# Seven-product (Winograd-style) blocks in the MLP down projection for the first three hidden slices, with its factor, PSUM and weight-split plumbing

A Trainium2 kernel in Tile, reviewed for correctness before it was run.

## The reference

~~~python
import jax, jax.numpy as jnp
from jax import lax
import numpy as np
D_MODEL = 2048
BATCH = 1
SEQ = 256
DEPTH = 1
HEAD_DIM = 128
N_HEADS_MOBA = D_MODEL // (2 * HEAD_DIM)
N_HEADS_FOX = D_MODEL // (2 * HEAD_DIM)
MOBA_WIDTH = N_HEADS_MOBA * HEAD_DIM
FOX_WIDTH = N_HEADS_FOX * HEAD_DIM
MOBA_BLOCK = 256
MOBA_TOPK = 3
MOBA_Q_CHUNK = 64
FOX_Q_BLOCK = 128
D_FF = 4 * D_MODEL
RMS_EPS = 1e-6
IN_WIDTHS = (MOBA_WIDTH, MOBA_WIDTH, MOBA_WIDTH,
             FOX_WIDTH, FOX_WIDTH, FOX_WIDTH,
             N_HEADS_FOX,
             D_MODEL, D_MODEL)
D_IN = sum(IN_WIDTHS)
kernel_name = "moba_fox_gated_hybrid_layer"
def rms_norm(x, g):
    xf = x.astype(jnp.float32)
    y = xf * lax.rsqrt(jnp.mean(xf * xf, axis=-1, keepdims=True) + RMS_EPS)
    return (y * g.astype(jnp.float32)).astype(x.dtype)
def split_heads(t, n_heads):
    b, s, _ = t.shape
    return t.reshape(b, s, n_heads, HEAD_DIM).transpose(0, 2, 1, 3)
def merge_heads(t):
    b, h, s, d = t.shape
    return t.transpose(0, 2, 1, 3).reshape(b, s, h * d)
def to_chunks(a, c):
    a = a.reshape(a.shape[:2] + (a.shape[2] // c, c) + a.shape[3:])
    return jnp.moveaxis(a, 2, 0)
def from_chunks(a):
    a = jnp.moveaxis(a, 0, 2)
    return a.reshape(a.shape[:2] + (a.shape[2] * a.shape[3],) + a.shape[4:])
def alibi_slopes(n_heads):
    return jnp.exp2(-8.0 * jnp.arange(1, n_heads + 1, dtype=jnp.float32) / n_heads)
def moba_attention(q, k, v):
    b, h, s, d = q.shape
    s_pad = -(-s // MOBA_BLOCK) * MOBA_BLOCK
    pad = ((0, 0), (0, 0), (0, s_pad - s), (0, 0))
    q, k, v = jnp.pad(q, pad), jnp.pad(k, pad), jnp.pad(v, pad)
    nb = s_pad // MOBA_BLOCK
    n_sel = min(MOBA_TOPK, nb)
    scale = HEAD_DIM ** -0.5
    slopes = alibi_slopes(h)[None, :, None]
    kb = k.reshape(b, h, nb, MOBA_BLOCK, d)
    vb = v.reshape(b, h, nb, MOBA_BLOCK, d)
    kmean = jnp.mean(kb.astype(jnp.float32), axis=3)
    gate = jnp.einsum('bhtd,bhnd->bhtn', q.astype(jnp.float32), kmean)
    q_blk = jnp.arange(s_pad) // MOBA_BLOCK
    past = jnp.arange(nb)[None, :] < q_blk[:, None]
    gate = jnp.where(past, gate, -jnp.inf)
    top_vals, sel = lax.top_k(gate, n_sel)
    valid = jnp.isfinite(top_vals)
    bi = jnp.arange(b)[:, None, None, None]
    hi = jnp.arange(h)[None, :, None, None]
    blk_off = jnp.arange(MOBA_BLOCK)
    def chunk(args):
        ci, qc, selc, validc = args
        q_pos = ci * MOBA_Q_CHUNK + jnp.arange(MOBA_Q_CHUNK)
        own = (ci * MOBA_Q_CHUNK) // MOBA_BLOCK
        k_own = lax.dynamic_index_in_dim(kb, own, axis=2, keepdims=False)
        v_own = lax.dynamic_index_in_dim(vb, own, axis=2, keepdims=False)
        dist_own = (q_pos[:, None] - (own * MOBA_BLOCK + blk_off)[None, :])
        s_own = jnp.einsum('bhcd,bhsd->bhcs', qc, k_own).astype(jnp.float32) * scale
        s_own = s_own - slopes[..., None] * jnp.abs(dist_own).astype(jnp.float32)
        s_own = jnp.where(dist_own >= 0, s_own, -jnp.inf)
        k_sel = kb[bi, hi, selc]
        v_sel = vb[bi, hi, selc]
        s_sel = jnp.einsum('bhcd,bhcjsd->bhcjs', qc, k_sel).astype(jnp.float32) * scale
        sel_pos = selc[..., None] * MOBA_BLOCK + blk_off
        dist_sel = jnp.abs(q_pos[None, None, :, None, None] - sel_pos).astype(jnp.float32)
        s_sel = s_sel - slopes[..., None, None] * dist_sel
        s_sel = jnp.where(validc[..., None], s_sel, -jnp.inf)
        c, j = selc.shape[2], selc.shape[3]
        scores = jnp.concatenate([s_sel.reshape(b, h, c, j * MOBA_BLOCK), s_own], axis=-1)
        p = jax.nn.softmax(scores, axis=-1).astype(v.dtype)
        p_sel = p[..., :j * MOBA_BLOCK].reshape(b, h, c, j, MOBA_BLOCK)
        p_own = p[..., j * MOBA_BLOCK:]
        return (jnp.einsum('bhcjs,bhcjsd->bhcd', p_sel, v_sel)
                + jnp.einsum('bhcs,bhsd->bhcd', p_own, v_own))
    nc = s_pad // MOBA_Q_CHUNK
    out = lax.map(chunk, (jnp.arange(nc), to_chunks(q, MOBA_Q_CHUNK),
                          to_chunks(sel, MOBA_Q_CHUNK), to_chunks(valid, MOBA_Q_CHUNK)))
    return from_chunks(out)[:, :, :s]
def forgetting_attention(q, k, v, f_logit, b_forget):
    b, h, s, d = q.shape
    scale = HEAD_DIM ** -0.5
    log_f = jax.nn.log_sigmoid(f_logit.astype(jnp.float32) + b_forget.astype(jnp.float32))
    c = jnp.cumsum(log_f, axis=1).transpose(0, 2, 1)
    key_pos = jnp.arange(s)
    def chunk(args):
        ci, qc, cq = args
        sc = jnp.einsum('bhcd,bhsd->bhcs', qc, k).astype(jnp.float32) * scale
        sc = sc + cq[..., None] - c[:, :, None, :]
        q_pos = ci * FOX_Q_BLOCK + jnp.arange(FOX_Q_BLOCK)
        sc = jnp.where(q_pos[:, None] >= key_pos[None, :], sc, -jnp.inf)
        p = jax.nn.softmax(sc, axis=-1).astype(v.dtype)
        return jnp.einsum('bhcs,bhsd->bhcd', p, v)
    nc = s // FOX_Q_BLOCK
    cq = c.reshape(b, h, nc, FOX_Q_BLOCK).transpose(2, 0, 1, 3)
    out = lax.map(chunk, (jnp.arange(nc), to_chunks(q, FOX_Q_BLOCK), cq))
    return from_chunks(out)
def setup_inputs(seed: int = 0) -> dict:
    key = jax.random.key(seed)
    ks = jax.random.split(key, 11)
    f32 = jnp.float32
    def normal(k, shape, scale):
        return jax.random.normal(k, shape, f32) * scale
    return {
        "x": normal(ks[0], (BATCH, SEQ, D_MODEL), 1.0),
        "norm_mix_g": 1.0 + normal(ks[1], (D_MODEL,), 0.02),
        "w_in": normal(ks[2], (D_MODEL, D_IN), D_MODEL ** -0.5),
        "b_forget": 2.0 + normal(ks[3], (N_HEADS_FOX,), 0.5),
        "w_proj_a": normal(ks[4], (MOBA_WIDTH, D_MODEL), MOBA_WIDTH ** -0.5),
        "w_proj_b": normal(ks[5], (FOX_WIDTH, D_MODEL), FOX_WIDTH ** -0.5),
        "w_out": normal(ks[6], (D_MODEL, D_MODEL), D_MODEL ** -0.5),
        "norm_mlp_g": 1.0 + normal(ks[7], (D_MODEL,), 0.02),
        "w_up": normal(ks[8], (D_MODEL, D_FF), D_MODEL ** -0.5),
        "w_down": normal(ks[9], (D_FF, D_MODEL), D_FF ** -0.5),
        "norm_final_g": 1.0 + normal(ks[10], (D_MODEL,), 0.02),
    }
def reference(x, norm_mix_g, w_in, b_forget, w_proj_a, w_proj_b, w_out,
              norm_mlp_g, w_up, w_down, norm_final_g):
    split_idx = list(np.cumsum(IN_WIDTHS)[:-1])
    for _ in range(DEPTH):
        hn = rms_norm(x, norm_mix_g)
        z = hn @ w_in
        q_a, k_a, v_a, q_b, k_b, v_b, f_logit, g_a, g_b = jnp.split(z, split_idx, axis=-1)
        a = moba_attention(split_heads(q_a, N_HEADS_MOBA), split_heads(k_a, N_HEADS_MOBA),
                           split_heads(v_a, N_HEADS_MOBA))
        bfx = forgetting_attention(split_heads(q_b, N_HEADS_FOX), split_heads(k_b, N_HEADS_FOX),
                                   split_heads(v_b, N_HEADS_FOX), f_logit, b_forget)
        a = merge_heads(a) @ w_proj_a
        bfx = merge_heads(bfx) @ w_proj_b
        merged = jax.nn.sigmoid(g_a) * a + jax.nn.sigmoid(g_b) * bfx
        x = x + merged @ w_out
        hm = rms_norm(x, norm_mlp_g)
        x = x + jnp.square(jax.nn.relu(hm @ w_up)) @ w_down
    return rms_norm(x, norm_final_g)
_drawn_inputs = setup_inputs
def setup_inputs(seed=0):
    import zlib
    import numpy as np
    out = dict(_drawn_inputs(seed))
    spreads = {}
    factors = {'norm_mix_g': 5.752, 'norm_mlp_g': 3.209, 'norm_final_g': 2.87}
    for name, (base, spread) in spreads.items():
        noise = np.random.default_rng([zlib.crc32(name.encode()), seed]).standard_normal(out[name].shape)
        drawn = base * np.exp(spread * noise) if base else spread * noise
        out[name] = __import__('jax').numpy.asarray(drawn.astype(out[name].dtype))
    for name, factor in factors.items():
        out[name] = (out[name] * factor).astype(out[name].dtype)
    return out
~~~

## The kernel before

This version passed the check below.

~~~python
from contextlib import ExitStack
import concourse.bass as bass
import concourse.tile as tile
from concourse import mybir
from concourse._compat import with_exitstack
FT = mybir.dt.float32
FR = mybir.dt.float32r
AF = mybir.ActivationFunctionType
OP = mybir.AluOpType
AX = mybir.AxisListType
D = 2048
S = 256
NT = 2
HD = 128
NH = 8
W = NH * HD
DFF = 4 * D
KT = D // 128
KP = KT // 2
EPS = 1e-6
SCALE = HD ** -0.5
NEG = -1.0e37
C_QA, C_KA, C_VA, C_QB, C_KB, C_VB, C_F = (i * W for i in range(7))
C_G = C_F + NH
RAW_BUFS = 3
HI_SLOTS = 12
LO_SLOTS = 10
WARM = 8
GN = 1024
SEVEN_X = (0, 2, 4, 6)
SEVEN_X1 = (0, 2, 4, 6)
A21, A11, A22, A12, S3, S1, S2, S4 = range(8)
D1, D2 = 4, 5
class Factors:
    def __init__(self, seven):
        self.count = [8 if j in seven else 6 for j in range(KP)]
        self.skip = [int(j in seven) for j in range(KP)]
        self.off = [sum(self.count[:j]) - sum(self.skip[:j + 1]) for j in range(KP)]
        self.total = sum(self.count) - sum(self.skip)
FX, FX1 = Factors(SEVEN_X), Factors(SEVEN_X1)
SIZE = max(FX.total, FX1.total)
FINAL = (((0, 512, "s"), (512, 512, "s"), (1024, 512, "s"), (1536, 512, "s")),
         ((0, 384, "s"), (768, 640, "v"), (384, 384, "s"), (1408, 640, "v")))
FF = 16
BANKS = (("P1", "P7"), ("P6", "P2"), ("P3", "P1"), ("P4", "P5"))
@with_exitstack
def hybrid_layer(ctx: ExitStack, tc, x, xt, gcols, w_in, w_f, b_forget, w_proj_a, w_proj_b, w_out,
                 w_up, w_down, norm_final_g, out):
    nc = tc.nc
    const = ctx.enter_context(tc.tile_pool(name="const", bufs=1))
    big = ctx.enter_context(tc.tile_pool(name="big", bufs=1))
    pair = ctx.enter_context(tc.tile_pool(name="pair", bufs=9))
    rows = ctx.enter_context(tc.tile_pool(name="rows", bufs=3))
    wraw = ctx.enter_context(tc.tile_pool(name="wraw", bufs=RAW_BUFS))
    work = ctx.enter_context(tc.tile_pool(name="work", bufs=2))
    psum = ctx.enter_context(tc.tile_pool(name="psum", bufs=1, space=bass.MemoryType.PSUM))
    ctx.enter_context(tc.manual_schedule())
    chunks = []
    raw = {}
    split = {}
    const.tile([128, 224], FT, name="pad")
    his = const.tile([128, HI_SLOTS, 512], FR, name="his")
    los = const.tile([128, LO_SLOTS, 512], FR, name="los")
    def add_chunk(kind, src, k0, c0):
        nk, ncol = (4, 512) if kind == "N" else (2, GN)
        chunks.append((kind, src[k0 * 128:(k0 + nk) * 128, c0:c0 + ncol].rearrange("(k p) c -> p k c", p=128)))
    def load(q):
        if q < len(chunks):
            raw[q] = wraw.tile([128, 4, 512], FT, name="raw")
            kind, ap = chunks[q]
            t = raw[q] if kind == "N" else raw[q].rearrange("p (k h) c -> p k (h c)", k=2)
            nc.sync.dma_start(out=t, in_=ap)
    def segments(pos, n, slots):
        res, i = [], 0
        while i < n:
            m = min(n - i, slots - (pos + i) % slots)
            res.append(((pos + i) % slots, i, m))
            i += m
        return res
    R, T = 0, 1
    PIECES = {"W": ((("B11",), R, slice(1, 2)), (("B22", "B21"), R, slice(2, 4)),
                    (("T3", "T2"), T, slice(1, 3)), (("T1", "T4"), T, slice(0, 4, 3))),
              "S": ((("B12", "B11"), R, slice(0, 2)), (("B22", "B21"), R, slice(2, 4))),
              "N": (((0, 1), R, slice(0, 2)), ((2, 3), R, slice(2, 4)))}
    PIECES["P"] = PIECES["S"]
    sums = {}
    live = []
    used = set()
    acts, dves = [], []
    taken = [0, 0, 0]
    added = set()
    closing = []
    def queue_pieces():
        for q, (kind, _) in enumerate(chunks):
            for i, piece in enumerate(PIECES[kind]):
                acts.append((q, i))
                dves.append((q, i))
    def source(q, i):
        names, where, sl = PIECES[chunks[q][0]][i]
        return names, (sums if where else raw)[q][:, sl]
    def emit_high(q, i):
        names, src = source(q, i)
        segs = segments(taken[0], len(names), HI_SLOTS)
        hi = [his[:, s + j] for s, _, m in segs for j in range(m)]
        for s, j, m in segs:
            nc.scalar.activation(his[:, s:s + m], src[:, j:j + m], AF.Copy)
        for n, h in zip(names, hi):
            split[q, n] = h, None
        taken[0] += len(names)
    def emit_low(q, i):
        names, src = source(q, i)
        for j, n in enumerate(names):
            s = (taken[1] + j) % LO_SLOTS
            split[q, n] = split[q, n][0], los[:, s]
            live.append((q, n))
        h0 = taken[1] % HI_SLOTS
        for s, j, m in segments(taken[1], len(names), LO_SLOTS):
            for h, jj, mm in segments(taken[1] + j, m, HI_SLOTS):
                nc.vector.tensor_tensor(los[:, s + jj:s + jj + mm], src[:, j + jj:j + jj + mm],
                                        his[:, h:h + mm].bitcast(FT), OP.subtract)
        taken[1] += len(names)
        if i == len(PIECES[chunks[q][0]]) - 1 or (chunks[q][0] == "W" and i == 1):
            if q in raw:
                del raw[q]
                load(q + RAW_BUFS)
            sums.pop(q, None) if i == 3 else None
    def emit_sums(q):
        r = raw[q]
        t = sums[q] = work.tile([128, 4, 512], FT, name="sum", bufs=1)
        nc.vector.tensor_tensor(t[:, 0:2], r[:, 1:3], r[:, 0:1].to_broadcast([128, 2, 512]), OP.add)
        nc.vector.tensor_tensor(t[:, 2], t[:, 0], r[:, 2], OP.add)
        nc.vector.tensor_tensor(t[:, 3], t[:, 2], r[:, 3], OP.add)
    def pump(*freed):
        used.update(freed)
        while live and live[0] in used:
            used.remove(live.pop(0))
            taken[2] += 1
        go = True
        while go:
            go = False
            if acts:
                q, i = acts[0]
                names, where, _ = PIECES[chunks[q][0]][i]
                if taken[0] + len(names) - taken[2] <= HI_SLOTS and q in (sums if where else raw):
                    emit_high(q, i)
                    acts.pop(0)
                    go = True
            if dves:
                q, i = dves[0]
                names, where, _ = PIECES[chunks[q][0]][i]
                n = len(names)
                if taken[1] + n - taken[2] <= LO_SLOTS and taken[1] + n <= taken[0]:
                    emit_low(q, i)
                    dves.pop(0)
                    go = True
                else:
                    c = q + (i == len(PIECES[chunks[q][0]]) - 1)
                    if not sums and not closing and c in raw and c not in added and chunks[c][0] == "W":
                        emit_sums(c)
                        added.add(c)
                        go = True
    plan = []
    def add_group(what, src, c0, first=False, seven=SEVEN_X):
        q = len(chunks)
        for j in range(KP):
            add_chunk("P" if first else "W" if j in seven else "S", src, 2 * j, c0)
        plan.append(("group", what, q, first))
    def add_block(what, src, n, k0, nk, banks):
        q = len(chunks)
        for k in range(k0, k0 + nk, 4):
            add_chunk("N", src, k, n * 512)
        plan.append(("block", what, q, nk // 4, banks))
    def add_proj(c):
        for i, (what, src) in enumerate((("pa", w_proj_a), ("pb", w_proj_b))):
            for n in (2 * c, 2 * c + 1):
                add_block((what, n), src, n, 0, NH, BANKS[2 * i + n % 2])
    for i, c0 in enumerate((C_QA, C_KA, C_VA, C_QB, C_KB, C_VB)):
        add_group(("qkv"[i % 3], i // 3), w_in, c0, i == 0)
    for c in range(2):
        for m in range(2):
            add_group(("g", m, c), w_in, C_G + m * D + c * GN)
        add_proj(c)
    for n in range(4):
        add_block(("o", n), w_out, n, 0, KT, BANKS[n])
    for f0 in range(0, DFF // 128, FF):
        for f in range(f0, f0 + FF, GN // 128):
            add_group(("up", f), w_up, f * 128, seven=SEVEN_X1)
        q = len(chunks)
        for k, n in ((0, 0), (0, 1), (8, 0), (8, 1), (0, 2), (8, 2), (0, 3), (8, 3)):
            for kk in (0, 4):
                add_chunk("N", w_down, f0 + k + kk, n * 512)
        plan.append(("down", f0, q))
    def tmp():
        return work.tile([128, 512], FT, name="tmp", bufs=5)
    xraw = [rows.tile([128, KP, S], FT, name="row") for _ in range(2)]
    raw[0] = wraw.tile([128, 4, 512], FT, name="raw")
    warm = tmp()[:, :128]
    nc.vector.memset(warm, 0.0)
    table = const.tile([128, 1], FT, name="table")
    nc.gpsimd.memset(table, 0.0)
    nc.scalar.activation(table, table, AF.Copy)
    pw = psum.tile([128, 512], FT, name="aux")
    for _ in range(WARM):
        nc.tensor.matmul(pw[:, :128], warm, warm, start=True, stop=True)
    def load_x(j):
        nc.sync.dma_start(out=xraw[j // 4][:, 2 * (j % 4):2 * (j % 4) + 2], in_=xt[:, 2 * j:2 * j + 2])
    gcol = const.tile([128, 2 * KT], FT, name="gcol")
    wf = tmp()[:, :KT * NH].rearrange("p (k h) -> p k h", k=KT)
    nc.scalar.dma_start(out=gcol, in_=gcols)
    nc.scalar.dma_start(out=wf, in_=w_f)
    load_x(0)
    for i in range(4):
        nc.sync.dma_start(out=raw[0][:, i], in_=chunks[0][1][:, i // 2, (i % 2) * 512:(i % 2 + 1) * 512])
        if i == 1:
            load_x(1)
    load(1)
    for j in range(2, 4):
        load_x(j)
    load(2)
    for j in range(4, KP):
        load_x(j)
    bB = const.tile([128, NT, NH], FT, name="bB")
    nc.scalar.dma_start(out=bB, in_=bass.AP(tensor=b_forget.tensor, offset=b_forget.offset,
                                            ap=[[0, 128], [0, NT], [1, NH]]))
    ident = const.tile([128, 128], FT, name="ident")
    nc.gpsimd.memset(ident, 0.0)
    nc.gpsimd.affine_select(out=ident, in_=ident, pattern=[[-1, 128]], compare_op=OP.not_equal,
                            fill=1.0, base=0, channel_multiplier=1)
    ones = const.tile([128, 128], FT, name="ones")
    nc.gpsimd.memset(ones, 1.0)
    tri = const.tile([128, 128], FT, name="tri")
    nc.gpsimd.affine_select(out=tri, in_=ones, pattern=[[1, 128]], compare_op=OP.is_ge,
                            fill=0.0, base=0, channel_multiplier=-1)
    expo = const.tile([128, NT], FT, name="expo")
    nc.gpsimd.memset(expo, -0.5)
    dist = const.tile([128, 384], FT, name="dist")
    mask = const.tile([128, 1, 128], FT, name="mask")
    nc.gpsimd.memset(mask, 0.0)
    for i in range(3):
        nc.gpsimd.iota(dist[:, i * 128:(i + 1) * 128], pattern=[[1, 128]],
                       base=-128 if i == 1 else 0, channel_multiplier=-1,
                       allow_small_or_imprecise_dtypes=True)
    for sl in (dist[:, :128], dist[:, 256:], mask[:, 0]):
        nc.gpsimd.affine_select(out=sl, in_=sl, pattern=[[-1, 128]], compare_op=OP.is_ge,
                                fill=NEG, base=0, channel_multiplier=1)
    tasks = []
    queue = []
    now = [0]
    def at(n, f, *a):
        tasks.append((n, f, a))
    def aux_at(n, f, *a):
        queue.append((n, f, a))
    def boundary():
        now[0] += 1
        due = [t for t in tasks if t[0] <= now[0]]
        tasks[:] = [t for t in tasks if t[0] > now[0]]
        for _, f, a in due:
            f(*a)
        ready = [t for t in queue if t[0] <= now[0]]
        if ready:
            t = min(ready, key=lambda t: t[0])
            queue.remove(t)
            t[1](*t[2])
    def aux_bank():
        return psum.tile([128, 512], FT, name="aux")
    def triple(p, a, w, first, last):
        (xh, xl), (wh, wl) = a, w
        n = p.shape[-1]
        for j, (l, r) in enumerate(((xh, wh), (xh, wl), (xl, wh))):
            nc.tensor.matmul(p, l, r[:, :n], start=first and j == 0, stop=last and j == 2)
    def bank(n):
        return psum.tile([128, 512], FT, name=n)
    EIGHT = (("B12", A21, "P5"), ("B12", D1, "P3"), ("B11", A11, "P2"), ("B11", A21, "P4"),
             ("B22", A22, "P5"), ("B22", D2, "P3"), ("B21", A12, "P2"), ("B21", A22, "P4"))
    LAST = (("B11", A11, "P2"), ("B11", A21, "P4"), ("B21", A12, "P2"), ("B21", A22, "P4"),
            ("B12", D1, "P3"), ("B22", D2, "P3"), ("B12", A21, "P5"), ("B22", A22, "P5"))
    FOUR = (("B12", A21, "P5"), ("B12", A11, "P3"), ("B11", A11, "P2"), ("B11", A21, "P4"),
            ("B22", A22, "P5"), ("B22", A12, "P3"), ("B21", A12, "P2"), ("B21", A22, "P4"))
    SEVEN_P = (("B11", A11, "P1"), ("B21", A12, "P2"), ("B22", S4, "P3"),
               ("T3", S3, "P7"), ("T2", S2, "P6"), ("T4", A22, "P4"), ("T1", S1, "P5"))
    def run_group(q, fa, lay, plain, beside=None):
        flat = []
        for j in range(KP):
            kind = chunks[q + j][0]
            table = {"P": FOUR, "S": LAST if j == KP - 1 else EIGHT, "W": SEVEN_P}[kind]
            half = 2 if kind == "W" else 3
            flat += [(j, w, i, p, m in (half, len(table) - 1)) for m, (w, i, p) in enumerate(table)]
        last = {s[3]: m for m, s in enumerate(flat)}
        last_use = {s[:2]: m for m, s in enumerate(flat)}
        b, done, c = {}, set(), None
        def ready(*names):
            if done.issuperset(names):
                done.difference_update(names)
                return True
        for m, (j, w, i, n, end) in enumerate(flat):
            first = n not in b
            if first:
                b[n] = bank(n)
            triple(b[n], factor(fa, lay, j, i), split[q + j, w], first, m == last[n])
            if m == last[n]:
                done.add(n)
            if last_use[j, w] == m:
                used.add((q + j, w))
            if plain:
                if end:
                    beside(j)
            else:
                if ready("P1", "P6", "P7"):
                    closing.append(q)
                    c = rows.tile([128, NT, 2, 512], FT, name="row")
                    nc.scalar.activation(c[:, 0, 1], b["P1"], AF.Copy)
                    nc.vector.tensor_tensor(c[:, 0, 0], b["P6"], c[:, 0, 1], OP.add)
                    nc.vector.tensor_tensor(c[:, 1, 0], b["P7"], c[:, 0, 0], OP.subtract)
                if ready("P2", "P4"):
                    nc.vector.tensor_tensor(c[:, 0, 1], c[:, 0, 1], b["P2"], OP.add)
                    nc.vector.tensor_tensor(c[:, 1, 1], b["P4"], c[:, 1, 0], OP.subtract)
                if ready("P3"):
                    nc.vector.tensor_tensor(c[:, 0, 0], b["P3"], c[:, 0, 0], OP.subtract)
                if ready("P5"):
                    p5 = b["P5"].rearrange("p (o c) -> p o c", o=1).to_broadcast([128, NT, 512])
                    nc.vector.tensor_tensor(c[:, :, 0], c[:, :, 0], p5, OP.add)
            if m < len(flat) - 1:
                if end:
                    boundary()
                pump()
        if plain:
            c = rows.tile([128, NT, 2, 512], FT, name="row")
            for tok, h, n in ((0, 1, "P2"), (1, 1, "P4"), (1, 0, "P5"), (0, 0, "P3")):
                nc.scalar.activation(c[:, tok, h], b[n], AF.Copy)
        closing.clear()
        return c.rearrange("p t h c -> p t (h c)")
    a21 = {}
    def factor(fa, lay, j, i):
        if i < lay.skip[j]:
            return a21[j]
        return fa[:, 0, lay.off[j] + i], fa[:, 1, lay.off[j] + i]
    def base_factors(f, fa, lay, j):
        o, i = lay.off[j], lay.skip[j]
        nc.scalar.activation(fa[:, 0, o + i:o + 4], f[:, i:4], AF.Copy)
        nc.vector.tensor_tensor(fa[:, 1, o + i:o + 4], f[:, i:4], fa[:, 0, o + i:o + 4].bitcast(FT), OP.subtract)
    def sum_factors(f, fa, lay, j):
        n, o = lay.count[j], lay.off[j]
        if n == 8:
            nc.vector.tensor_tensor(f[:, S3:S1 + 1], f[:, A21:A21 + 1].to_broadcast([128, 2, 128]),
                                    f[:, A11:A22 + 1], OP.subtract)
            nc.vector.tensor_tensor(f[:, S2], f[:, S1], f[:, A11], OP.subtract)
            nc.vector.tensor_tensor(f[:, S4], f[:, S2], f[:, A12], OP.add)
        else:
            nc.vector.tensor_tensor(f[:, D1:D2 + 1], f[:, A11:A12 + 1:2], f[:, A21:A22 + 1:2], OP.subtract)
        nc.scalar.activation(fa[:, 0, o + 4:o + n], f[:, 4:n], AF.Copy)
        nc.vector.tensor_tensor(fa[:, 1, o + 4:o + n], f[:, 4:n], fa[:, 0, o + 4:o + n].bitcast(FT), OP.subtract)
    def run_halves(q, act, outs, h0, h1, k0, nk, free=True):
        for h in range(h0, h1):
            for kk in range(2):
                k = k0 + 2 * (h - h0) + kk
                hi, lo = split[q + h // 2, 2 * (h % 2) + kk]
                for tok, c0, n, p in outs:
                    triple(p[:, :n], (act(k, 0, tok), act(k, 1, tok)),
                           (hi[:, c0:c0 + n], lo[:, c0:c0 + n]), k == 0, k == nk - 1)
                if free:
                    used.add((q + h // 2, 2 * (h % 2) + kk))
                if kk == 0:
                    pump()
            if h < h1 - 1:
                boundary()
                pump()
    def pair_act(tiles, i0=0):
        def act(k, s, tok):
            return tiles[i0 + k // 2][:, k % 2, s, tok * 128:(tok + 1) * 128]
        return act
    def whole(ps):
        return [(tok, 0, 512, ps[tok]) for tok in range(NT)]
    def sum_squares(src, acc):
        junk = tmp()
        nc.scalar.activation(junk, src, AF.Square, accum_out=acc)
    xT = big.tile([128, 2, SIZE, 128], FR, name="big")
    fx = {}
    first21 = pair.tile([128, 2, 4, 128], FR, name="pr")
    def x_base(j):
        f = fx[j] = pair.tile([128, 8, 128], FT, name="pr")
        for kk in range(2):
            k = 2 * j + kk
            nc.scalar.activation(f[:, 2 * kk:2 * kk + 2], xraw[j // 4][:, k % KP].rearrange("p (t c) -> p t c", t=2),
                                 AF.Copy, scale=gcol[:, k:k + 1])
        base_factors(f, xT, FX, j)
        if j in SEVEN_X:
            h, l = a21[j] = [first21[:, i, SEVEN_X.index(j)] for i in range(2)]
            nc.scalar.activation(h, f[:, A21], AF.Copy)
            nc.vector.tensor_tensor(l, f[:, A21], h.bitcast(FT), OP.subtract)
        if j == 3:
            xraw[0] = None
    def x_sums(j):
        sum_factors(fx.pop(j), xT, FX, j)
    ssq = const.tile([128, NT], FT, name="ssq")
    mean = const.tile([128, NT], FT, name="mean")
    rstd = const.tile([128, NT], FT, name="rstd")
    rstq = const.tile([128, NT], FT, name="rstq")
    xs = {}
    def x_load(tok):
        xs[tok] = rows.tile([128, D], FT, name="row")
        nc.sync.dma_start(out=xs[tok], in_=x[0, tok * 128:(tok + 1) * 128, :])
    def x_stats(tok):
        t = xs.pop(tok)
        nc.scalar.activation(t, t, AF.Square, accum_out=ssq[:, tok:tok + 1])
    def x_rstd():
        nc.vector.tensor_scalar(mean, ssq, 1.0 / D, EPS, op0=OP.mult, op1=OP.add)
        nc.gpsimd.tensor_tensor(rstd, mean, expo, op=OP.pow)
        nc.vector.tensor_scalar(rstq, rstd, SCALE, None, op0=OP.mult)
    queue_pieces()
    x_base(0)
    for i in range(2):
        acts.pop(0)
        dves.pop(0)
        names = PIECES["P"][i][0]
        for j, n in enumerate(names):
            m = 2 * i + j
            nc.scalar.activation(his[:, m], raw[0][:, m], AF.Copy)
            nc.vector.tensor_tensor(los[:, m], raw[0][:, m], his[:, m].bitcast(FT), OP.subtract)
            split[0, n] = his[:, m], los[:, m]
            live.append((0, n))
            taken[0] += 1
            taken[1] += 1
    del raw[0]
    load(RAW_BUFS)
    wfs = const.tile([128, KT, 2, NH], FR, name="wfs")
    nc.scalar.activation(wfs[:, :, 0], wf, AF.Copy)
    nc.vector.tensor_tensor(wfs[:, :, 1], wf, wfs[:, :, 0].bitcast(FT), OP.subtract)
    x_base(1)
    pump()
    for j in range(2, KP):
        at(2 * j - 3, x_base, j)
    for j in range(KP):
        at(2 * j + 2, x_sums, j)
    at(3, x_load, 0)
    at(7, x_load, 1)
    at(9, x_stats, 0)
    at(12, x_stats, 1)
    at(13, x_rstd)
    pf = aux_bank()
    half = [0]
    def forget_matmuls(j):
        half[0] += 1
        if half[0] % 2:
            return
        for kk, (a0, a1) in enumerate(((A11, A21), (A12, A22))):
            k = 2 * j + kk
            for tok, a in ((0, a0), (1, a1)):
                h, l = factor(xT, FX, j, a)
                nc.tensor.matmul(pf[:, 32 * tok:32 * tok + 16], h,
                                 wfs[:, k].rearrange("p s h -> p (s h)"), start=k == 0 and tok == 0, stop=False)
                nc.tensor.matmul(pf[:, 32 * tok + 16:32 * tok + 24], l, wfs[:, k, 0],
                                 start=False, stop=k == KT - 1 and tok == 1)
    state = {}
    heads = {}
    cum = const.tile([128, NT, 64], FT, name="cum")
    nc.gpsimd.memset(cum, 0.0)
    cumT = const.tile([64, S], FR, name="cumT")
    sel = const.tile([64, NH], FR, name="sel")
    nc.vector.tensor_tensor(sel, ident[:64, :NH], ident[:64, 32:32 + NH], OP.add)
    def forget():
        z = const.tile([128, NT, NH], FT, name="fz")
        e = const.tile([128, NT, NH], FT, name="fe")
        u = const.tile([128, NT, NH], FT, name="fu")
        l = const.tile([128, NT, NH], FT, name="fl")
        s = const.tile([128, NT, 24], FT, name="fs")
        nc.scalar.activation(s, pf[:, :64].rearrange("p (t c) -> p t c", t=NT)[:, :, :24], AF.Copy)
        nc.vector.tensor_tensor(e, s[:, :, 8:16], s[:, :, 16:24], OP.add)
        nc.vector.tensor_tensor(u, e, s[:, :, 0:8], OP.add)
        for tok in range(NT):
            nc.vector.scalar_tensor_tensor(z[:, tok], u[:, tok], rstd[:, tok:tok + 1], bB[:, tok],
                                           op0=OP.mult, op1=OP.add)
        nc.vector.scalar_tensor_tensor(e, z, -1.0, z, op0=OP.mult, op1=OP.min)
        nc.scalar.activation(e, e, AF.Exp)
        nc.vector.tensor_scalar(u, e, 1.0, None, op0=OP.add)
        nc.scalar.activation(l, u, AF.Ln)
        nc.vector.scalar_tensor_tensor(e, u, -1.0, e, op0=OP.add, op1=OP.subtract)
        nc.vector.reciprocal(u, u)
        nc.vector.tensor_tensor(e, e, u, OP.mult)
        nc.vector.tensor_tensor(l, l, e, OP.subtract)
        nc.vector.scalar_tensor_tensor(z, z, 0.0, l, op0=OP.min, op1=OP.subtract)
        state["logf"] = z
    def forget_cumsum():
        z = state["logf"]
        p0 = aux_bank()
        nc.tensor.matmul(p0[:, :NH], tri, z[:, 0], start=True, stop=True)
        nc.tensor.matmul(p0[:, NH:2 * NH], ones, z[:, 0], start=True, stop=False)
        nc.tensor.matmul(p0[:, NH:2 * NH], tri, z[:, 1], start=False, stop=True)
        for c in (0, 32):
            nc.scalar.activation(cum[:, :, c:c + NH], p0[:, :2 * NH].rearrange("p (t h) -> p t h", t=NT), AF.Copy)
    def forget_rows():
        p1 = aux_bank()
        for tok in range(NT):
            nc.tensor.transpose(p1[:64, tok * 128:(tok + 1) * 128], cum[:, tok], ident)
        nc.scalar.activation(cumT, p1[:64, :S], AF.Copy)
        lo = cumT[32:]
        nc.vector.tensor_tensor(lo, p1[32:64, :S], lo.bitcast(FT), OP.subtract)
    def fox_bias(h):
        p = aux_bank()
        nc.tensor.matmul(p[:, :S], sel[:, h:h + 1].to_broadcast([64, 128]), cumT, start=True, stop=True)
        nb = tmp()[:, :384]
        nc.scalar.activation(nb[:, :128], p[:, :128], AF.Copy, scale=-1.0)
        nc.scalar.activation(nb[:, 128:], p[:, :S], AF.Copy, scale=-1.0)
        ends = nb.rearrange("p (b c) -> p b c", b=3)[:, 0:3:2]
        nc.gpsimd.tensor_tensor(ends, ends, mask.to_broadcast([128, 2, 128]), op=OP.add)
        state["nb", h] = nb
    SL = ((0, slice(0, 128)), (1, slice(128, 384)))
    def att_scores(h):
        q, k = state.pop(("q", h)), state.pop(("k", h))
        p = aux_bank()
        nc.tensor.matmul(p[:, :128], q[:, :128], k[:, :128], start=True, stop=True)
        nc.tensor.matmul(p[:, 128:384], q[:, 128:], k, start=True, stop=True)
        t = tmp()[:, :384]
        nc.scalar.activation(t, p[:, :384], AF.Copy)
        if h < NH:
            nc.vector.scalar_tensor_tensor(t, dist, 2.0 ** (-8.0 * (h + 1) / NH), t,
                                           op0=OP.mult, op1=OP.add)
        else:
            nb = state.pop(("nb", h - NH))
            for tok, sl in SL:
                nc.vector.scalar_tensor_tensor(t[:, sl], t[:, sl], cum[:, tok, h - NH:h - NH + 1], nb[:, sl],
                                               op0=OP.add, op1=OP.add)
        st = work.tile([128, 6], FT, name="stat", bufs=4)
        for tok, sl in SL:
            nc.vector.tensor_reduce(st[:, tok:tok + 1], t[:, sl], axis=AX.X, op=OP.max, negate=True)
        state["prob", h] = t, st
        at(now[0] + 1, att_exp, h)
        at(now[0] + 2, att_norm, h)
    def att_exp(h):
        t, st = state["prob", h]
        for tok, sl in SL:
            nc.scalar.activation(t[:, sl], t[:, sl], AF.Exp, bias=st[:, tok:tok + 1],
                                 accum_out=st[:, 2 + tok:3 + tok])
    def att_norm(h):
        t, st = state["prob", h]
        nc.vector.reciprocal(st[:, 4:6], st[:, 2:4])
        for tok, sl in SL:
            nc.vector.tensor_scalar(t[:, sl], t[:, sl], st[:, 4 + tok:5 + tok], None, op0=OP.mult)
    def att_transpose(h):
        t, st = state.pop(("prob", h))
        p = aux_bank()
        for i in range(3):
            nc.tensor.transpose(p[:, i * 128:(i + 1) * 128], t[:, i * 128:(i + 1) * 128], ident)
        pt = tmp()[:, :384]
        nc.scalar.activation(pt, p[:, :384], AF.Copy)
        state["probT", h] = pt
    def att_values(j):
        v = state["v", 2 * j // NH]
        p = aux_bank()
        for i in range(2):
            h = 2 * j + i
            pt = state.pop(("probT", h))
            c = h % NH * HD
            sl = slice(c, c + HD)
            nc.tensor.matmul(p[:, i * S:(i + 1) * S], v[:, 0, sl], pt[:, :S], start=True, stop=False)
            nc.tensor.matmul(p[:, i * S + 128:(i + 1) * S], v[:, 1, sl], pt[:, S:], start=False, stop=True)
        o = heads[j] = pair.tile([128, 2, 2, S], FR, name="pr")
        t = tmp().rearrange("p (i s) -> p i s", i=2)
        nc.scalar.activation(t, p.rearrange("p (i s) -> p i s", i=2), AF.Copy)
        nc.scalar.activation(o[:, :, 0], t, AF.Copy)
        nc.vector.tensor_tensor(o[:, :, 1], t, o[:, :, 0].bitcast(FT), OP.subtract)
        if 2 * j % NH == NH - 2:
            del state["v", 2 * j // NH]
    def attention(n0, m):
        for j in range(NH // 2):
            h = m * NH + 2 * j
            n = n0 + 8 * j
            for i in range(2):
                if m:
                    aux_at(n + 2 * i - 1, fox_bias, h + i - NH)
                aux_at(n + 2 * i, att_scores, h + i)
                aux_at(n + 2 * i + 5, att_transpose, h + i)
            aux_at(n + 10, att_values, h // 2)
    def transposed_pair(src, i, order=(0, 1)):
        p = psum.tile([128, 2, S], FT, name="aux")
        for c in range(2):
            for s, tok in enumerate(order):
                nc.tensor.transpose(p[:, c, s * 128:(s + 1) * 128],
                                    src[:, tok, (i + c) * 128:(i + c + 1) * 128], ident)
        return p
    def qk_transpose(kind, h, c, i):
        p = transposed_pair(c, i)
        if kind == "q":
            state["qk", h] = pair.tile([128, 2, 2, S], FT, name="pr")
        qk = state["qk", h]
        m = 0 if kind == "q" else 1
        nc.scalar.activation(qk[:, :, m], p, AF.Copy)
        for j in range(2):
            state[kind, h + j] = qk[:, j, m]
        if kind == "k":
            del state["qk", h]
    const.tile([128, 256], FT, name="pad2")
    acc2 = const.tile([128, NT, 4], FT, name="acc2")
    inv2 = const.tile([128, NT], FT, name="inv2")
    acc3 = const.tile([128, NT, 5], FT, name="acc3")
    fst = const.tile([128, NT, 2], FT, name="fst")
    gates = {}
    merged = {}
    x1 = {}
    hT = {}
    ref = {}
    def scaled(c, r, func=AF.Copy):
        for tok in range(NT):
            nc.scalar.activation(c[:, tok], c[:, tok], func, scale=r[:, tok:tok + 1])
    def relu(c):
        for tok in range(NT):
            nc.scalar.activation(c[:, tok], c[:, tok], AF.Relu)
    def proj_evac(n, ps, m):
        a, b = gates[0, n // 2], gates[1, n // 2]
        sl = slice(n % 2 * 512, (n % 2 + 1) * 512)
        for tok in range(NT):
            t = (a, b)[m][:, tok, sl]
            nc.vector.tensor_tensor(t, t, ps[tok], OP.mult)
            if m:
                nc.vector.tensor_tensor(a[:, tok, sl], a[:, tok, sl], b[:, tok, sl], OP.add)
    def merged_transpose(i):
        c, j = divmod(i, 4)
        p = transposed_pair(gates[0, c], 2 * j)
        t = merged[i] = pair.tile([128, 2, 2, S], FR, name="pr")
        m = tmp().rearrange("p (c s) -> p c s", c=2)
        nc.scalar.activation(m, p, AF.Copy)
        nc.scalar.activation(t[:, :, 0], m, AF.Copy)
        nc.vector.tensor_tensor(t[:, :, 1], m, t[:, :, 0].bitcast(FT), OP.subtract)
        if j == 3:
            del gates[0, c], gates[1, c]
    def out_evac(n, ps):
        sl = slice(n * 512, (n + 1) * 512)
        for tok in range(NT):
            t = x1[tok][:, sl]
            nc.vector.tensor_tensor(t, t, ps[tok], OP.add)
        for tok in range(NT):
            sum_squares(x1[tok][:, sl], acc2[:, tok, n:n + 1])
    def x1_transpose(j):
        p = psum.tile([128, 2, NT, 128], FT, name="aux")
        for c in range(2):
            for s, tok in enumerate((1, 0)):
                nc.tensor.transpose(p[:, c, s], x1[tok][:, (2 * j + c) * 128:(2 * j + c + 1) * 128], ident)
        f = pair.tile([128, 8, 128], FT, name="pr")
        for c in range(2):
            k = KT + 2 * j + c
            nc.scalar.activation(f[:, 2 * c:2 * c + 2], p[:, c], AF.Copy, scale=gcol[:, k:k + 1])
        base_factors(f, ref["x1T"], FX1, j)
        sum_factors(f, ref["x1T"], FX1, j)
    def mlp_scale():
        nc.vector.tensor_reduce(inv2, acc2, axis=AX.X, op=OP.add)
        nc.vector.tensor_scalar(inv2, inv2, 1.0 / D, EPS, op0=OP.mult, op1=OP.add)
        nc.vector.reciprocal(inv2, inv2)
    def up_transpose(f, c, i):
        p = transposed_pair(c, i)
        t = tmp().rearrange("p (c s) -> p c s", c=2)
        nc.scalar.activation(t, p, AF.Square)
        h = hT[(f + i) // 2] = pair.tile([128, 2, 2, S], FR, name="pr")
        nc.scalar.activation(h[:, :, 0], t, AF.Copy)
        nc.vector.tensor_tensor(h[:, :, 1], t, h[:, :, 0].bitcast(FT), OP.subtract)
    def down_part(n, p, tok):
        t = x1[tok][:, n * 512:(n + 1) * 512]
        nc.vector.scalar_tensor_tensor(t, p, inv2[:, tok:tok + 1], t, op0=OP.mult, op1=OP.add)
    def final_part(c0, n, p, tok, acc):
        t = x1[tok][:, c0:c0 + n]
        nc.vector.scalar_tensor_tensor(t, p[:, :n], inv2[:, tok:tok + 1], t, op0=OP.mult, op1=OP.add)
        junk = tmp()
        nc.vector.scalar_tensor_tensor(junk[:, :n], t, 1.0, t, op0=OP.mult, op1=OP.mult, accum_out=acc)
    def final_gain(c0, n, tok):
        t = x1[tok][:, c0:c0 + n]
        nc.vector.tensor_tensor(t, t, ref["gB"][:, c0:c0 + n], OP.mult)
    def final_add(tok, i):
        st = fst[:, tok, 0:1]
        if i == 2:
            nc.vector.tensor_reduce(st, acc3[:, tok, :3], axis=AX.X, op=OP.add)
            nc.vector.tensor_scalar(st, st, 1.0 / D, EPS, op0=OP.mult, op1=OP.add)
        else:
            nc.vector.scalar_tensor_tensor(st, acc3[:, tok, i:i + 1], 1.0 / D, st, op0=OP.mult, op1=OP.add)
    def finish(tok, gain):
        st = fst[:, tok]
        nc.gpsimd.tensor_tensor(st[:, 1:2], st[:, 0:1], expo[:, 0:1], op=OP.pow)
        final_gain(*gain, tok)
        for c0, n, eng in FINAL[tok]:
            t = x1[tok][:, c0:c0 + n]
            if eng == "v":
                nc.vector.tensor_scalar(t, t, st[:, 1:2], None, op0=OP.mult)
            else:
                nc.scalar.activation(t, t, AF.Copy, scale=st[:, 1:2])
            nc.sync.dma_start(out=out[0, tok * 128:(tok + 1) * 128, c0:c0 + n], in_=t)
    def run_down(f0, q):
        act = pair_act(hT, f0 // 2)
        last = f0 + FF == DFF // 128
        ps = [[bank(n) for n in BANKS[i]] for i in range(2)]
        for i, (k, n) in enumerate(((0, 0), (0, 1), (8, 0), (8, 1))):
            run_halves(q + 2 * i, act, whole(ps[n]), 0, 4, k, FF)
            if k:
                down_evac(n, ps[n], last)
            boundary()
            pump()
        ps = [bank(n) for n in BANKS[2]]
        run_halves(q + 8, act, whole(ps), 0, 8, 0, FF)
        down_evac(2, ps, last)
        boundary()
        pump()
        ps = [bank(n) for n in BANKS[3]]
        if not last:
            run_halves(q + 12, act, whole(ps), 0, 8, 0, FF)
            down_evac(3, ps, last)
            boundary()
            pump()
            return
        c0 = 3 * 512
        pb = bank("P6")
        outs = ((0, 0, 512, ps[0]), (1, 0, 256, ps[1]), (1, 256, 256, pb))
        mid = 5
        run_halves(q + 12, act, outs, 0, mid, 0, FF)
        run_halves(q + 12, act, outs[:1], mid, 8, 2 * mid, FF, False)
        final_part(c0, 512, ps[0], 0, acc3[:, 0, 3:4])
        final_add(0, 3)
        finish(0, (c0, 512))
        run_halves(q + 12, act, outs[1:2], mid, 8, 2 * mid, FF, False)
        final_part(c0, 256, ps[1], 1, acc3[:, 1, 3:4])
        run_halves(q + 12, act, outs[2:], mid, 8, 2 * mid, FF)
        final_part(c0 + 256, 256, pb, 1, acc3[:, 1, 4:5])
        final_add(1, 3)
        final_add(1, 4)
        finish(1, (c0, 512))
    def down_evac(n, ps, last):
        for tok in range(NT):
            if not last:
                down_part(n, ps[tok], tok)
            else:
                final_part(n * 512, 512, ps[tok], tok, acc3[:, tok, n:n + 1])
                final_gain(n * 512, 512, tok)
                if n == 2:
                    final_add(tok, 2)
    def load_x1():
        for tok in range(NT):
            x1[tok] = rows.tile([128, D], FT, name="row")
            nc.scalar.dma_start(out=x1[tok], in_=x[0, tok * 128:(tok + 1) * 128, :])
    def load_gain():
        ref["gB"] = rows.tile([128, D], FT, name="row")
        nc.scalar.dma_start(out=ref["gB"], in_=bass.AP(tensor=norm_final_g.tensor, offset=norm_final_g.offset,
                                                       ap=[[0, 128], [1, D]]))
    for step, what, q, *more in plan:
        if step == "group":
            kind, n = what[:2]
            plain = more[0]
            if kind == "up" and n == 0:
                assert not [t for t in queue if t[1] is not x1_transpose]
            c = run_group(q, *((ref["x1T"], FX1) if kind == "up" else (xT, FX)), plain, forget_matmuls if plain else None)
            t0 = now[0] + 1
            if kind == "q":
                if plain:
                    first21 = None
                    a21.clear()
                    forget()
                    aux_at(t0 + 2, forget_cumsum)
                    aux_at(t0 + 4, forget_rows)
                at(t0 + 1, scaled, c, rstq)
            elif kind == "k":
                at(t0 + 1, scaled, c, rstd)
            elif kind == "v":
                at(t0 + 1, scaled, c, rstd)
                state["v", n] = c
                if n == 0:
                    attention(t0 + 2, 0)
            elif kind == "g":
                if what[2]:
                    at(t0 + 1, scaled, c, rstd, AF.Sigmoid)
                gates[n, what[2]] = c
            else:
                at(t0 + 1, relu, c)
                for i in range(0, GN // 128, 2):
                    aux_at(t0 + 3 + i // 2, up_transpose, n, c, i)
            if kind in "qk":
                for i in range(0, NH, 2):
                    aux_at(t0 + 3 + i // 2, qk_transpose, kind, n * NH + i, c, i)
                if kind == "k" and n:
                    attention(t0 + 8, 1)
            del c
            boundary()
            pump()
            if kind == "g" and what[2] == 0 and n == 1:
                assert not queue and not tasks, (queue, tasks)
                for m in range(2):
                    scaled(gates[m, 0], rstd, AF.Sigmoid)
        elif step == "block":
            kind, n = what
            nch, banks = more
            ps = [bank(b) for b in banks]
            if kind in ("pa", "pb"):
                m = kind == "pb"
                run_halves(q, pair_act(heads, m * NH // 2), whole(ps),
                           0, 2 * nch, 0, 4 * nch)
                proj_evac(n, ps, m)
                t0 = now[0] + 1
                if n == 3:
                    for k in range(NH // 2):
                        del heads[m * NH // 2 + k]
                    for i in range(0, 4):
                        aux_at(t0 + i, merged_transpose, 4 * m + i)
            else:
                if n == 0:
                    at(now[0] + 3, load_x1)
                run_halves(q, pair_act(merged), whole(ps), 0, 2 * nch, 0, 4 * nch)
                if n == 0:
                    xT = None
                    ref["x1T"] = big.tile([128, 2, SIZE, 128], FR, name="big")
                out_evac(n, ps)
                for i in range(2):
                    aux_at(now[0] + 2 + 3 * i, x1_transpose, 2 * n + i)
                if n == 3:
                    merged.clear()
                    at(now[0] + 2, mlp_scale)
            boundary()
            pump()
        else:
            if what + FF == DFF // 128:
                at(now[0] + 7, load_gain)
            run_down(what, q)
            for k in range(FF // 2):
                del hT[what // 2 + k]
    assert not tasks and not queue
_OUTS = [((1, S, D), "float32")]
def kernel(**inputs):
    import numpy as _np
    import concourse.bacc as _bacc
    import concourse.tile as _tile
    from concourse import mybir as _mybir
    from concourse.bass_utils import run_bass_kernel_spmd as _run
    def tiles(a):
        return a.reshape(KT, 128, -1).transpose(1, 0, 2)
    given = {n: _np.asarray(a) for n, a in inputs.items()}
    xt = tiles(given["x"][0].T)
    laid = {
        "x": given["x"],
        "xt": _np.concatenate([xt[:, :, 128:], xt[:, :, :128]], axis=2),
        "gcols": _np.concatenate([given[n].reshape(KT, 128).T for n in ("norm_mix_g", "norm_mlp_g")], axis=1),
        "w_in": given["w_in"],
        "w_f": tiles(given["w_in"][:, C_F:C_F + NH]),
    }
    for n in ("b_forget", "w_proj_a", "w_proj_b", "w_out", "w_up", "w_down", "norm_final_g"):
        laid[n] = given[n]
    nc = _bacc.Bacc("TRN2", target_bir_lowering=False, num_devices=1, dynamic_dma_scratch_size=1024)
    arrays, args = {}, []
    for name, a in laid.items():
        a = _np.ascontiguousarray(a)
        arrays[f"in_{name}_dram"] = a
        args.append(nc.dram_tensor(f"in_{name}_dram", a.shape, _mybir.dt.from_np(a.dtype), kind="ExternalInput").ap())
    for i, (shape, dtype) in enumerate(_OUTS):
        dt = _mybir.dt.from_np(_np.dtype(dtype))
        args.append(nc.dram_tensor(f"out_{i}_dram", shape, dt, kind="ExternalOutput").ap())
    with _tile.TileContext(nc) as tc:
        hybrid_layer(tc, *args)
    r = _run(nc, [arrays], core_ids=[0])
    got = tuple(r.results[0][f"out_{i}_dram"] for i in range(len(_OUTS)))
    return got[0]
~~~

## The change

The down projection of every hidden slice except the last is rewritten as two 1024-column groups of eight paired weight chunks. Pair `j = 4` uses seven block products instead of eight. The hidden-side sums S1 to S4 are built once per slice in a small `hsum` pool and reused by both column groups. PSUM banks P5 and P1 each serve twice inside a group, and finished products are scaled by `inv2` and added straight into the residual `x1`. The two padding tiles are dropped to make room.

~~~diff
--- before.py
+++ after.py
@@ -41,8 +41,9 @@
 SIZE = max(FX.total, FX1.total)
 FINAL = (((0, 512, "s"), (512, 512, "s"), (1024, 512, "s"), (1536, 512, "s")),
          ((0, 384, "s"), (768, 640, "v"), (384, 384, "s"), (1408, 640, "v")))
 FF = 16
+SEVEN_H = (4,)
 BANKS = (("P1", "P7"), ("P6", "P2"), ("P3", "P1"), ("P4", "P5"))
 @with_exitstack
 def hybrid_layer(ctx: ExitStack, tc, x, xt, gcols, w_in, w_f, b_forget, w_proj_a, w_proj_b, w_out,
                  w_up, w_down, norm_final_g, out):
@@ -50,16 +51,16 @@
     const = ctx.enter_context(tc.tile_pool(name="const", bufs=1))
     big = ctx.enter_context(tc.tile_pool(name="big", bufs=1))
     pair = ctx.enter_context(tc.tile_pool(name="pair", bufs=9))
     rows = ctx.enter_context(tc.tile_pool(name="rows", bufs=3))
+    hsum = ctx.enter_context(tc.tile_pool(name="hsum", bufs=len(SEVEN_H)))
     wraw = ctx.enter_context(tc.tile_pool(name="wraw", bufs=RAW_BUFS))
     work = ctx.enter_context(tc.tile_pool(name="work", bufs=2))
     psum = ctx.enter_context(tc.tile_pool(name="psum", bufs=1, space=bass.MemoryType.PSUM))
     ctx.enter_context(tc.manual_schedule())
     chunks = []
     raw = {}
     split = {}
-    const.tile([128, 224], FT, name="pad")
     his = const.tile([128, HI_SLOTS, 512], FR, name="his")
     los = const.tile([128, LO_SLOTS, 512], FR, name="los")
     def add_chunk(kind, src, k0, c0):
         nk, ncol = (4, 512) if kind == "N" else (2, GN)
@@ -185,8 +186,14 @@
     for f0 in range(0, DFF // 128, FF):
         for f in range(f0, f0 + FF, GN // 128):
             add_group(("up", f), w_up, f * 128, seven=SEVEN_X1)
         q = len(chunks)
+        if f0 + FF < DFF // 128:
+            for c0 in range(0, D, GN):
+                plan.append(("dgroup", (f0, c0), len(chunks)))
+                for j in range(KP):
+                    add_chunk("W" if j in SEVEN_H else "P", w_down, f0 + 2 * j, c0)
+            continue
         for k, n in ((0, 0), (0, 1), (8, 0), (8, 1), (0, 2), (8, 2), (0, 3), (8, 3)):
             for kk in (0, 4):
                 add_chunk("N", w_down, f0 + k + kk, n * 512)
         plan.append(("down", f0, q))
@@ -587,17 +594,17 @@
         for j in range(2):
             state[kind, h + j] = qk[:, j, m]
         if kind == "k":
             del state["qk", h]
-    const.tile([128, 256], FT, name="pad2")
     acc2 = const.tile([128, NT, 4], FT, name="acc2")
     inv2 = const.tile([128, NT], FT, name="inv2")
     acc3 = const.tile([128, NT, 5], FT, name="acc3")
     fst = const.tile([128, NT, 2], FT, name="fst")
     gates = {}
     merged = {}
     x1 = {}
     hT = {}
+    hS = {}
     ref = {}
     def scaled(c, r, func=AF.Copy):
         for tok in range(NT):
             nc.scalar.activation(c[:, tok], c[:, tok], func, scale=r[:, tok:tok + 1])
@@ -650,8 +657,19 @@
         nc.scalar.activation(t, p, AF.Square)
         h = hT[(f + i) // 2] = pair.tile([128, 2, 2, S], FR, name="pr")
         nc.scalar.activation(h[:, :, 0], t, AF.Copy)
         nc.vector.tensor_tensor(h[:, :, 1], t, h[:, :, 0].bitcast(FT), OP.subtract)
+        if f // FF * FF + FF < DFF // 128 and (f + i) % FF // 2 in SEVEN_H:
+            at(now[0] + 1, hidden_sums, (f + i) // 2, t)
+    def hidden_sums(k, t):
+        a = t.rearrange("p c (t s) -> p (c t) s", t=2)
+        u = tmp().rearrange("p (f s) -> p f s", f=4)
+        nc.vector.tensor_tensor(u[:, 0:2], a[:, 1:2].to_broadcast([128, 2, 128]), a[:, 0:4:3], OP.subtract)
+        nc.vector.tensor_tensor(u[:, 2], u[:, 1], a[:, 0], OP.subtract)
+        nc.vector.tensor_tensor(u[:, 3], u[:, 2], a[:, 2], OP.add)
+        g = hS[k] = hsum.tile([128, 2, 4, 128], FR, name="hs")
+        nc.scalar.activation(g[:, 0], u, AF.Copy)
+        at(now[0] + 1, lambda: nc.vector.tensor_tensor(g[:, 1], u, g[:, 0].bitcast(FT), OP.subtract))
     def down_part(n, p, tok):
         t = x1[tok][:, n * 512:(n + 1) * 512]
         nc.vector.scalar_tensor_tensor(t, p, inv2[:, tok:tok + 1], t, op0=OP.mult, op1=OP.add)
     def final_part(c0, n, p, tok, acc):
@@ -679,8 +697,62 @@
                 nc.vector.tensor_scalar(t, t, st[:, 1:2], None, op0=OP.mult)
             else:
                 nc.scalar.activation(t, t, AF.Copy, scale=st[:, 1:2])
             nc.sync.dma_start(out=out[0, tok * 128:(tok + 1) * 128, c0:c0 + n], in_=t)
+    BEFORE = tuple((w, i, {"P5": "P5a"}.get(p, p)) for w, i, p in FOUR)
+    AFTER = tuple((w, i, {"P5": "P1b"}.get(p, p)) for w, i, p in FOUR)
+    FINAL_P = (("B12", A21, "P1b"), ("B22", A22, "P1b"), ("B11", A11, "P2"), ("B21", A12, "P2"),
+               ("B12", A11, "P3"), ("B22", A12, "P3"), ("B11", A21, "P4"), ("B21", A22, "P4"))
+    def hidden_factor(k, i):
+        if i >= S3:
+            return hS[k][:, 0, i - S3], hS[k][:, 1, i - S3]
+        kk, tok = i // 2, 1 - i % 2
+        sl = slice(tok * 128, (tok + 1) * 128)
+        return hT[k][:, kk, 0, sl], hT[k][:, kk, 1, sl]
+    def run_dgroup(f0, c0, q):
+        flat = []
+        for j in range(KP):
+            table = (SEVEN_P if j in SEVEN_H else BEFORE if j < SEVEN_H[0] else FINAL_P if j == KP - 1 else AFTER)
+            half = 2 if j in SEVEN_H else 3
+            flat += [(j, w, i, p, m in (half, len(table) - 1)) for m, (w, i, p) in enumerate(table)]
+        last = {s[3]: m for m, s in enumerate(flat)}
+        last_use = {s[:2]: m for m, s in enumerate(flat)}
+        b, done, c = {}, set(), None
+        def part(tok, h):
+            return x1[tok][:, c0 + h * 512:c0 + (h + 1) * 512]
+        def add(src, tok, dst):
+            nc.vector.scalar_tensor_tensor(dst, src, inv2[:, tok:tok + 1], dst, op0=OP.mult, op1=OP.add)
+        for m, (j, w, i, n, end) in enumerate(flat):
+            first = n not in b
+            if first:
+                b[n] = bank(n[:2])
+            triple(b[n], hidden_factor(f0 // 2 + j, i), split[q + j, w], first, m == last[n])
+            if last_use[j, w] == m:
+                used.add((q + j, w))
+            if m == last[n]:
+                done.add(n)
+                for p, tok, h in (("P5a", 1, 0), ("P1b", 1, 0), ("P2", 0, 1), ("P3", 0, 0), ("P4", 1, 1)):
+                    if n == p:
+                        add(b[n], tok, part(tok, h))
+                if n in ("P1", "P6", "P7") and done.issuperset(("P1", "P6", "P7")):
+                    c = rows.tile([128, NT, 2, 512], FT, name="row")
+                    nc.scalar.activation(c[:, 0, 1], b["P1"], AF.Copy)
+                    nc.vector.tensor_tensor(c[:, 0, 0], b["P6"], c[:, 0, 1], OP.add)
+                    nc.vector.tensor_tensor(c[:, 1, 0], b["P7"], c[:, 0, 0], OP.subtract)
+                    nc.scalar.activation(c[:, 1, 1], c[:, 1, 0], AF.Copy, scale=-1.0)
+                if n == "P5":
+                    nc.vector.tensor_tensor(c[:, 0, 0], b["P5"], c[:, 0, 0], OP.subtract)
+                    nc.vector.tensor_tensor(c[:, 1, 0], b["P5"], c[:, 1, 0], OP.add)
+                    for tok in range(NT):
+                        at(now[0] + 2 + tok, add, c[:, tok].rearrange("p h c -> p (h c)"), tok,
+                           x1[tok][:, c0:c0 + GN])
+                    c = None
+            if m < len(flat) - 1:
+                if end:
+                    boundary()
+                pump()
+        boundary()
+        pump()
     def run_down(f0, q):
         act = pair_act(hT, f0 // 2)
         last = f0 + FF == DFF // 128
         ps = [[bank(n) for n in BANKS[i]] for i in range(2)]
@@ -807,8 +879,15 @@
                     merged.clear()
                     at(now[0] + 2, mlp_scale)
             boundary()
             pump()
+        elif step == "dgroup":
+            f0, c0 = what
+            run_dgroup(f0, c0, q)
+            if c0 + GN == D:
+                for k in range(FF // 2):
+                    del hT[f0 // 2 + k]
+                    hS.pop(f0 // 2 + k, None)
         else:
             if what + FF == DFF // 128:
                 at(now[0] + 7, load_gain)
             run_down(what, q)
~~~

## The check

The check is the build for the chip, then a run in the instruction-level simulator with its race detector on. The run must end, and the outputs must be finite and agree with the reference within bounds. The ways it can end:

A. it passes
B. a data race: two accesses to the same memory (SBUF, PSUM or DRAM) that nothing orders, a PSUM bank conflict among them
C. a semaphore race: a wait that different increments can meet, or an increment or clear that is not ordered with a wait and can change what the wait sees
D. deadlock or hang: instructions wait on each other for ever, whether the build finds the cycle, the simulator stops, or the run times out
E. NaN or inf turns up in an output or on the way
F. wrong values: finite, but they differ from the reference by more than the check allows
G. a read of memory that was never written or still holds another tile's data, or an access out of bounds
H. the build refuses the kernel: no space, an operand or instruction that the hardware rules do not allow, or a check of the builder such as low-precision accumulation
I. the chip stops the program with an error

## The review, before the run

**Algebra.** `emit_sums` gives T1=B11+B12, T3=B12+B22, T2=T1+B22 and T4=T2+B21. In `hidden_sums`, `a` is (A11, A21, A12, A22), so `u` is S3=A21-A11, S1=A21-A22, S2=S1-A11 and S4=S2+A12. This matches `sum_factors` and the `i - S3` indexing.
- The closing code gives C11=P1+P2, C21=P4-(P7-P1-P6), C12=P3-(P1+P6)+P5 and C22=(P7-P1-P6)+P5, and each expands correctly.
- `c[:, 1, 1]` is taken as `-c[:, 1, 0]` before P5 is added.
- P2, P3, P4, P5a and P1b go to the right (tok, h) quarters.
- `hidden_factor` maps i=0..3 to (kk 0 tok 1), (0,0), (1,1), (1,0), which are A21, A11, A22, A12.

**PSUM tags (bufs=1).**
- P5a ends at j=3, m=4 and is read by `add` there. The new P5 tile is first written at j=4, m=6.
- P1 is read by ScalarE after P6 (j=4, m=4). P1b starts at j=5.
- P1b ends at j=7, m=1, before the next group needs P1.
- Each accumulation group owns its bank, so no `start` clears another group's bits. No old tile is touched after its successor's first write.

**Hidden factors.** Let t0 be the boundary count when `run_dgroup` begins after the second up group.
- `relu` runs at t0+1, and the transposes of pairs 4..7 run at t0+3..t0+6.
- `hidden_sums` runs at t0+4 and its low part at t0+5.
- Each j has two boundaries, so j=4 starts after t0+8. All of `hT[4..7]` and `hS` are written in trace order before use.
- The queue has no backlog, since a group has sixteen boundaries.

**Weight-split ring (12 high, 10 low slots).** `emit_sums(W)` must precede `emit_low(W, 1)`, which drops `raw`.
- At the end of j=0 the low ring holds chunks 1 and 2 and half of 3, ten slots, so the head blocks at (3,1). The `else` branch then emits the sums for chunk 4, with raw 3, 4 and 5 loaded.
- W's last piece is split at j=3, m=1.
- `FINAL_P` frees late (1 at m=4, 2 at m=6, 1 at m=7). For the following up group, sums for its first W are emitted when the head blocks at (7,1).
- That W's T1/T4 are split at j=7, m=4, in time. No `None` low factor is reached.

**Rows (3 slots).** `x1` takes two. The up group's `c` is last read at t0+6, and the dgroup `c` is created at about t0+9. Its adds run at t0+11 and t0+12, before the group ends.

**Other pools.** `pair` needs 8 of 9. `tmp` has at most a few of 5 live. `hs` needs one tile per slice, and the old one is finished before the next is written.

**Space.** This place deserves the least trust. Without pads, const is 52,224 B, big 53,248, pair 36,864, rows 24,576, wraw 24,576 and work 18,560. With `hsum` at 4,096 the total is 214,144 B, against 211,968 before. The Trainium skill (SBUF) gives 224 KiB active, less the descriptor scratch. The kernel sets `dynamic_dma_scratch_size=1024`, which leaves about 223 KiB (228,352 B). It would fail only if 16 KiB stayed reserved regardless.

The pads were never accessed, so removing them only moves addresses. Every operand stays 4-byte aligned.

**Operand rules.** Each VectorE instruction here has at most one PSUM input, and GpSimd gets no new work. `hS` is written as float32r by ScalarE and VectorE, as the other factors are. The rearranges only split or merge contiguous dimensions.

**Numerics.** One pair in eight uses sums of up to four terms, with the same three-matmul split already used in the up groups. Extra rounding is negligible. `inv2` is ready long before use.

**Ordering.** Every access goes through tiles, so Tile generates the waits. The deferred adds into `x1` share VectorE with the direct ones.

Chances: A 86%, B 1%, C 0.5%, D 2%, E 0.5%, F 3%, G 1%, H 5.5%, I 0.5%.

Forecast: A

## The result

The version passed the check. It also gave the right result on a Trainium2 chip.

## Which parts matter

Each of these was run through the same check:

- the change without its part at lines 189 to 189 (from `for k, n in ((0, 0), (0, 1), (8, 0), (8, 1), (0, 2), (8, 2), (0, 3), (`) of the kernel before: passed the check

## Why

The version passed the check and gave the right result on a Trainium2 chip. The run without the insertion before line 189 also passed. There `run_down` handles every slice, while the `hsum` pool, the removed pads and `hidden_sums` stay. So those parts hold without `run_dgroup`, and the full version's pass covers `run_dgroup` itself. No run shown fails, so every slip below is not run.

**Two sums in one bank.** P5 of the seven-product step belongs in both C12 and C22, while the plain products named P5 in `FOUR` belong only in token block 1. `BEFORE` and `AFTER` rename them `P5a` and `P1b`, and `bank(n[:2])` gives those accumulators tiles of tags P5 and P1.
- `P5a` ends at j=3, m=4 and is added into `x1` there. The new P5 is first written at j=4, m=6.
- P1 is read at j=4, m=4. `P1b` begins at j=5.
- Without the rename, plain products would enter C12 too and the values would be wrong.
- A second seven-product step at j=6 would leave P1 with later writes while `P1b` at j=5 wants its only slot.

**Signs.** `c[:, 1, 1]` takes `-c[:, 1, 0]` in the closing block after P6, before P5 is added to `c[:, 1, 0]`. Taken later, C21 would carry P5.

**Factors in time.** The count is t0 when `run_dgroup` starts. Pair 4 is transposed at t0+3, `hidden_sums` runs at t0+4 and its low part at t0+5. Each j has two boundaries, so j=4 starts after t0+8. Were pair 4's products moved to the first step of the group, `hT` and `hS` would be looked up before pair 4 is in them.

**Weight sums.** `emit_sums` is reached only when the head of `dves` cannot be emitted, and `emit_low` drops `raw` after the W chunk's second piece. At the end of j=0 the ten low slots hold chunks 1, 2 and half of 3. The head blocks at piece 1 of chunk 3, where `c = q + (i == ...)` is 4, with raw 3, 4 and 5 loaded. The sums are made there. Had the head never blocked before the W chunk's second piece, `raw` would be gone, and the T pieces would never be split.

**One `hs` slot.** Each of the first three slices writes one tile and reads it at j=4 of both column groups. The next slice's tile comes two up groups later. In the run without `dgroup`, nothing pops `hS`, yet three tiles passed through the one slot.

**Space.** The tiles sum to 214,144 B per partition, 2,176 more than before: 4,096 for `hsum`, less 1,920 of pads. The Trainium skill's SBUF page gives 224 KiB less a 16 KiB descriptor scratch, which is 212,992 B. The kernel passes `dynamic_dma_scratch_size=1024`. Since it built, the full 16 KiB cannot have been reserved, given that sum.

The evidence does not settle the exact reserve, the size of the extra rounding or whether TensorE time is saved.

## On a chip

The chip run gave the right result, so correctness there is shown by that run. PSUM collisions, which the Trainium skill's PSUM page says raise an error and can return wrong data, are among what the check's race detector covers; in `run_dgroup` each accumulator has its own bank while it is live, by the tags in the code. Speed on the chip is not shown.

## The review in hindsight

The forecast was right. What decided it was counting: PSUM tile lifetimes per j and m, boundary numbers for `hidden_sums` against the start of j=4, and the low ring filling to ten slots so that `emit_sums` runs for chunk 4.

Space was named the place of least trust, and the sum was worked out. The build bears out the reading that `dynamic_dma_scratch_size=1024` shrinks the reserve, since 214,144 B exceeds the about 208 KiB left under a full 16 KiB.

Some steps were asserted rather than counted, such as the few live `tmp` tiles and "the old one is finished before the next is written" for the `hs` slot. The count for the `hs` slot is short: both column groups read the tile at j=4, and two up groups run before the next write. "The queue has no backlog, since a group has sixteen boundaries" is also brief, but the four transposes at t0+3 to t0+6 fit one per boundary.

## What to carry to other kernels

When one PSUM tag serves two accumulators in a group, write down the last write and last read of the first and the first write of the second, and check that a product bound for two outputs shares no accumulator with one bound for a single output, unless other factors cancel the extra term, as D1 and D2 do in `EIGHT`. When operands are prepared by deferred tasks, count boundaries up to the first use. When a pool is added, total the bytes per partition and compare them with the capacity under the scratch size the kernel actually requests.
